# A change to a kernel

A Trainium2 kernel in Tile. Each change is traced through the code before it is run; then its result is given, and at the end why.

## The inputs

From the reference program:

~~~python
D_MODEL = 1024
BATCH = 1
SEQ = 1024
DEPTH = 1
HEAD_DIM = 64
BLK = 128
A_GROUPS = ((128, 1), (512, 4), (2048, 16))
A_HEADS = 4
B_Q_HEADS = 8
B_KV_HEADS = 2
B_WINDOW = 128
C_HEADS = 4
N_BRANCH = 3
NUM_BUCKETS = 32
MAX_DISTANCE = max(w for w, _ in A_GROUPS)
D_FF = 4 * D_MODEL
CONV_WIDTH = 3
EPS = 1e-6
A_WIDTH = A_HEADS * HEAD_DIM
B_WIDTH = B_Q_HEADS * HEAD_DIM
C_WIDTH = C_HEADS * HEAD_DIM
B_GROUP = B_Q_HEADS // B_KV_HEADS
N_A_GROUP_HEADS = len(A_GROUPS) * A_HEADS
N_BIAS_HEADS = N_A_GROUP_HEADS + B_Q_HEADS
A_QKV_COLS = 3 * N_A_GROUP_HEADS * HEAD_DIM
B_Q_COLS = B_WIDTH
B_KV_COLS = 2 * B_KV_HEADS * HEAD_DIM
C_QKV_COLS = 3 * C_WIDTH
GATE_COLS = N_BRANCH * D_MODEL
OFF_B_Q = A_QKV_COLS
OFF_B_KV = OFF_B_Q + B_Q_COLS
OFF_C = OFF_B_KV + B_KV_COLS
OFF_GATE = OFF_C + C_QKV_COLS
IN_COLS = OFF_GATE + GATE_COLS
SCALE = HEAD_DIM ** -0.5
kernel_name = 'hybrid_dilated_swa_stickbreak_convffn'
_drawn_inputs = setup_inputs
def setup_inputs(seed: int = 0) -> dict:
    key = jax.random.key(seed)
    ks = jax.random.split(key, 17)
    def nrm(k, shape, scale):
        return jax.random.normal(k, shape, jnp.float32) * scale
    def gain(k):
        return 1.0 + nrm(k, (DEPTH, D_MODEL), 0.1)
    return {
        'x': nrm(ks[0], (BATCH, SEQ, D_MODEL), 1.0),
        'rel_bias': nrm(ks[1], (NUM_BUCKETS, N_BIAS_HEADS), 0.5),
        'attn_pre_norm': gain(ks[2]),
        'w_in': nrm(ks[3], (DEPTH, D_MODEL, IN_COLS), D_MODEL ** -0.5),
        'b_gate': nrm(ks[4], (DEPTH, N_BRANCH, D_MODEL), 0.1),
        'sinks': nrm(ks[5], (DEPTH, B_Q_HEADS), 0.5),
        'w_br_a': nrm(ks[6], (DEPTH, A_WIDTH, D_MODEL), A_WIDTH ** -0.5),
        'w_br_b': nrm(ks[7], (DEPTH, B_WIDTH, D_MODEL), B_WIDTH ** -0.5),
        'w_br_c': nrm(ks[8], (DEPTH, C_WIDTH, D_MODEL), C_WIDTH ** -0.5),
        'w_out': nrm(ks[9], (DEPTH, D_MODEL, D_MODEL), D_MODEL ** -0.5),
        'attn_post_norm': gain(ks[10]),
        'ffn_pre_norm': gain(ks[11]),
        'w_up': nrm(ks[12], (DEPTH, D_MODEL, 2 * D_FF), D_MODEL ** -0.5),
        'conv_w': nrm(ks[13], (DEPTH, CONV_WIDTH, 2 * D_FF), CONV_WIDTH ** -0.5),
        'conv_b': nrm(ks[14], (DEPTH, 2 * D_FF), 0.02),
        'w_down': nrm(ks[15], (DEPTH, D_FF, D_MODEL), D_FF ** -0.5),
        'ffn_post_norm': gain(ks[16]),
    }
def setup_inputs(seed=0):
    import zlib
    import numpy as np
    out = dict(_drawn_inputs(seed))
    spreads = {}
    factors = {'sinks': 8.0, 'conv_b': 3.48}
    for name, (base, spread) in spreads.items():
        noise = np.random.default_rng([zlib.crc32(name.encode()), seed]).standard_normal(out[name].shape)
        drawn = base * np.exp(spread * noise) if base else spread * noise
        out[name] = __import__('jax').numpy.asarray(drawn.astype(out[name].dtype))
    for name, factor in factors.items():
        out[name] = (out[name] * factor).astype(out[name].dtype)
    return out
~~~

## The kernel

This version passes the check below. Parts that the changes do not touch are left out, as marked.

~~~python
import math
from contextlib import ExitStack
import numpy as np
import concourse.bass as bass
import concourse.tile as tile
from concourse import mybir
from concourse._compat import with_exitstack
F32 = mybir.dt.float32
F32R = mybir.dt.float32r
BF16 = mybir.dt.bfloat16
AF = mybir.ActivationFunctionType
ALU = mybir.AluOpType
PSUM = bass.MemoryType.PSUM
DRAM = bass.MemoryType.DRAM
P = 128
T = 1024
D = 1024
KT = D // P
DFF = 4096
NB = T // P
EPS = 1e-6
SCALE = 0.125
# ... lines 23 to 30 left out
C_NEG, C_L, C_NL, C_ID, C_SEL = 0, 128, 256, 384, 512
NQK = 21
# ... lines 33 to 61 left out
def decoder_kernel(ctx, tc, x, rel_bias, attn_pre, w_in, b_gate, sinks, w_br_a, w_br_b, w_br_c,
# ... lines 63 to 68 left out
    const = ctx.enter_context(tc.tile_pool(name="const", bufs=1))
    mb = ExitStack()
    mbuf = mb.enter_context(tc.tile_pool(name="mbuf", bufs=1))
    scratch = ctx.enter_context(tc.tile_pool(name="scratch", bufs=1, space=DRAM))
# ... lines 73 to 75 left out
    ident = const.tile([P, P], F32, name="ident")
# ... lines 77 to 81 left out
    qk_d = scratch.tile([NQK, 2, P, T], F32, name="qk_d")
    v_d = scratch.tile([9, P, NB, P], F32, name="v_d")
# ... lines 84 to 86 left out
    def dram_bc(v):
        return bass.AP(v.tensor, v.offset, [[0, P], [1, v.shape[-1]]])
    def rstd_of(pool, ss, tag):
        ms = pool.tile([P, 1], F32, tag=tag + "m", name="ms", bufs=4)
        nc.vector.tensor_scalar(ms, ss, 1.0 / D, EPS, op0=ALU.mult, op1=ALU.add)
        rs = pool.tile([P, 1], F32, tag=tag + "r", name="rs", bufs=4)
        nc.gpsimd.tensor_tensor(rs, ms, half[:, 0:1], op=ALU.pow)
        return rs
    def split(hi, lo, src, scale=1.0):
        nc.scalar.activation(hi, src, AF.Copy, scale=scale)
# ... lines 97 to 100 left out
    def sub(o, a, b):
        nc.vector.tensor_tensor(o, a, b, op=ALU.subtract)
    def add(o, a, b):
        nc.vector.tensor_tensor(o, a, b, op=ALU.add)
    PASSES = ((0, 0), (0, 1), (1, 0))
    def mm3_steps(ps, st, mv, nk, start=True, stop=True, **kw):
# ... lines 107 to 113 left out
        for _ in mm3_steps(*args, **kw):
            pass
    def tok(n):
        return slice(512 * n, 512 * n + 512)
# ... lines 118 to 154 left out
    class Strassen:
# ... lines 156 to 158 left out
        def mv(self, name):
# ... lines 160 to 163 left out
        def weights(self):
            if len(self.raw) == len(self.got):
                self.load()
            self.got.append(weights_first(self.raw[len(self.got)]))
# ... lines 168 to 176 left out
        def products(self, f, ug, uv):
# ... lines 178 to 180 left out
            mm3(a, W["P6"], self.mv("T2"), 4, **CH)
            nc.scalar.copy(ug[:, tok(1)], a)
            c = self.bank_b("st_c")
            mm3(c, W["P5"], self.mv("T1"), 4)
            nc.scalar.copy(uv[:, tok(1)], c)
            mm3(a, W["P7"], self.mv("T3"), 4, **CH)
            add(uv[:, tok(1)], uv[:, tok(1)], a)
            mm3(c, W["P3"], self.mv("22"), 4, **CH)
            add(ug[:, tok(1)], ug[:, tok(1)], c)
            mm3(a, W["P4"], self.mv("T4"), 4, **CH)
            nc.scalar.copy(uv[:, tok(0)], a)
        def products_begin(self, f, ug, uv):
            W, (a, b) = self.got[f], self.begun[f]
            c, d = self.bank_b("st_c"), self.bank_d("st_d")
            mm3(c, W["P5"], self.mv("T1"), 4)
            mm3(d, W["P3"], self.mv("22"), 4)
            nc.scalar.copy(ug[:, tok(0)], a)
            add(ug[:, tok(0)], ug[:, tok(0)], b)
            mm3(a, W["P6"], self.mv("T2"), 4, **CH)
            nc.scalar.copy(ug[:, tok(1)], a)
            add(ug[:, tok(1)], ug[:, tok(1)], c)
            add(ug[:, tok(1)], ug[:, tok(1)], d)
            nc.scalar.copy(uv[:, tok(1)], c)
            mm3(a, W["P7"], self.mv("T3"), 4, **CH)
            add(uv[:, tok(1)], uv[:, tok(1)], a)
            mm3(a, W["P4"], self.mv("T4"), 4, **CH)
            nc.scalar.copy(uv[:, tok(0)], a)
        def run(self, ubuf, last=None):
            n = len(self.pairs)
            for f in range(n):
# ... lines 211 to 216 left out
                if f + 2 < n:
                    self.weights()
# ... lines 219 to 221 left out
    def operand(S, hbuf, name):
        pool, tag = {"T2": (hbuf, "HA"), "T1": (hbuf, "HB"), "T3": (hbuf, "HC"),
                     "T4": (mbuf, "WP"), "22": (mbuf, "M1")}[name]
        S.B[name] = pool.tile([P, 2, 4, 512], F32R, tag=tag, name="b" + name)
    def operand_build(S, hfs, ks, cols):
        f11, f21 = hfs[0][:, ks, cols], hfs[0][:, slice(4 + ks.start, 4 + ks.stop), cols]
        f12, f22 = hfs[1][:, ks, cols], hfs[1][:, slice(4 + ks.start, 4 + ks.stop), cols]
        def put_b(name, src):
            split(S.B[name][:, 0, ks, cols], S.B[name][:, 1, ks, cols], src)
        def t1():
            nc.gpsimd.tensor_tensor(f11, f12, f11, op=ALU.subtract)
            put_b("T1", f11)
        def t23():
            nc.gpsimd.tensor_tensor(f12, f22, f12, op=ALU.subtract)
            put_b("22", f22)
            sub(f11, f22, f11)
            put_b("T2", f11)
            put_b("T3", f12)
        def t4():
            sub(f21, f21, f11)
            put_b("T4", f21)
        return t1, t23, t4
    p1a = ExitStack()
    hbuf = p1a.enter_context(tc.tile_pool(name="hbuf", bufs=1))
# ... lines 246 to 260 stand in the diff
    pairs = [(QA + 2 * g + p, KA + 2 * g + p) for p in range(2) for g in range(3)]
    pairs += [(QB, QB + 1), (QB + 2, QB + 3), (QC, KC), (QC + 1, KC + 1)]
    pairs += [(VA + 2 * g, VA + 2 * g + 1) for g in range(3)] + [(VC, VC + 1), (KB, VB)]
    pairs += [(GT + 2 * i, GT + 2 * i + 1) for i in range(12)]
    proj = Strassen(w_in, pairs, lambda name: pse.tile([P, 512], F32, tag="e", name=name), bank_z)
    proj.wb = wb
    xts = [(hbuf if n == 0 else mbuf).tile([P, 4, D], F32, tag="HA" if n == 0 else "WP", name=f"x{n}") for n in range(2)]
    xts = [xts[tt // 4][:, tt % 4, :] for tt in range(NB)]
    for tt in range(NB):
# ... lines 270 to 275 left out
    ps = bank_z("ps_g0")
    nc.tensor.transpose(ps[:, :KT], grow, ident[:KT, :KT])
# ... lines 278 to 280 left out
    hfs = [mbuf.tile([P, KT, 512], F32, tag=t, name=f"hf{n}") for n, t in enumerate(("HD", "M0"))]
    def rms(tt):
        ss = wb.tile([P, 1], F32, tag="ss", name="ss", bufs=8)
        nc.scalar.activation(junk[:, tt % 2], xts[tt], AF.Square, accum_out=ss)
        rs = rstd_of(wb, ss, "a")
        nc.vector.tensor_scalar(xts[tt], xts[tt], rs, None, op0=ALU.mult)
    def to_channels(grp, k):
        ps = bank_z("ps_xT")
        for i in range(4):
            nc.tensor.transpose(ps[:, i * P : i * P + P], xts[4 * grp + i][:, k * P : k * P + P], ident)
        nc.scalar.activation(hfs[grp][:, k, :], ps, AF.Copy, scale=g_attn[:, k : k + 1])
    for tt in range(4):
        rms(tt)
    proj.weights()
# ... lines 295 to 301 left out
    proj.weights()
# ... lines 303 to 305 left out
    builds = [operand_build(proj, hfs, slice(k, k + 1), slice(0, 512)) for k in range(4)]
# ... lines 307 to 316 left out
    ubuf = mbuf.tile([P, 2, 2, T], F32, tag="M0", name="ubuf")
# ... lines 318 to 320 left out
    def init_vectors():
        buf = mbuf.tile([P, 4096], F32, tag="HD", name="ibuf")
# ... lines 323 to 356 left out
    QK = [c for pr in pairs for c in pr if c < GT and not (VA <= c < VA + 6 or c == VB or c >= VC)]
    VS = [c for pr in pairs for c in pr if VA <= c < VA + 6 or c == VB or VC <= c < GT]
    hst = {}
    def keep_qk(c, u, r):
        dil = dil_of(c)
        scale = SCALE if QA <= c < KA or QB <= c < KB or QC <= c < KC else 1.0
        hi, lo = (hst["b"][:, r, part, :] for part in range(2))
# ... lines 364 to 366 left out
        nc.scalar.activation(res(hi.bitcast(F32R)), src, AF.Copy, scale=scale)
        if scale == 1.0:
            nc.vector.tensor_tensor(res(lo.bitcast(F32R)), src, res(hi), op=ALU.subtract)
        else:
            nc.vector.scalar_tensor_tensor(res(lo.bitcast(F32R)), src, scale, res(hi), op0=ALU.mult, op1=ALU.subtract)
        nc.gpsimd.dma_start(qk_d[QK.index(c)].rearrange("a p t -> p a t"), hst["b"][:, r])
    def keep_v(c, u, r):
        dil = dil_of(c)
        if T // dil < P:
            by_r = hst["b"][:, r, 1, :]
            nc.scalar.copy(by_r.rearrange("p (r l) -> p r l", r=dil), by_residue(u, dil))
            u, dil = by_r, 1
        v = hst["b"][:, r, 0, :].rearrange("p (i c) -> p i c", i=NB)
        for n in range(2):
            ps = bank_z("ps_v")
            for i in range(4):
                b = 4 * n + i
                r, l = divmod(b * P, T // dil)
                t0 = dil * l + r
                nc.tensor.transpose(ps[:, i * P : i * P + P], u[:, t0 : t0 + dil * (P - 1) + 1 : dil], ident)
            nc.vector.tensor_copy(v[:, 4 * n : 4 * n + 4, :], ps.rearrange("p (i c) -> p i c", i=4))
        nc.gpsimd.dma_start(v_d[VS.index(c)], v)
    def keep(f, us):
        if f in (0, 14):
            hst["b"] = mbuf.tile([P, 2, 2, T], F32, tag="HD", name="hst")
        for r in range(2):
            c, u = pairs[f][r], us[r]
            if c in QK:
                keep_qk(c, u, r)
            elif c in VS:
                keep_v(c, u, r)
            else:
                i = c - GT
                hst["sig"] = nc.scalar.activation(u, u, AF.Sigmoid, bias=bg[:, i : i + 1])
                nc.gpsimd.dma_start(gate_d[i], u)
        if f == 13:
            init_vectors()
    ph1, pr1 = ExitStack(), ExitStack()
    units_up = []
# ... lines 406 to 412 stand in the diff
        off = rep_d.offset + h0 * P * 384 + (255 if own_only else 127)
        nc.sync.dma_start(b[:, :, :w], bass.AP(rep_d.tensor, off, [[383, P], [P * 384, 2], [1, w]]))
        if own_only:
            nc.vector.memset(b[64:128, :, 0:64], NEG)
        return b
    HR = (slice(0, 64), slice(64, 128))
    own_rows = HR
# ... lines 420 to 432 stand in the diff
    def load_k(pool, u, c, heads=(0, 1)):
        u["k"], u["kl"] = [], pool.tile([P, T], F32R, tag="kl", name="kl")
        for hh in range(2):
            if hh == 0 or heads[0] != heads[1]:
                t = pool.tile([P, T], F32R, tag=f"k{hh}", name=f"k{hh}")
                fill_k(t, c, heads[hh])
            u["k"].append(t)
            load_rows(u["kl"][HR[hh]], qk_d[QK.index(c), 1, HR[heads[hh]]])
    def load_v(pool, u, c):
        u["v"] = pool.tile([P, NB, P], F32, tag="v", name="v")
        nc.sync.dma_start(u["v"], v_d[VS.index(c)])
    def load_A(p, g):
        def go(pool, u):
            if "bias" not in u:
                u["bias"] = bias_pair(4 * g + 2 * p, g == 2)
            load_q(pool, u, QA + 2 * g + p)
            load_k(pool, u, KA + 2 * g + p)
            load_v(pool, u, VA + 2 * g + p)
        return go
    def load_B(p):
        def go(pool, u):
            u["bias"] = bias_pair(12 + 2 * p, False)
            load_q(pool, u, QB + p)
            load_k(pool, u, KB, (p // 2, p // 2))
# ... lines 457 to 481 stand in the diff
    psb.close()
# ... lines 483 to 499 stand in the diff
    nc.vector.tensor_copy(tri, cst[:, : 2 * P].rearrange("p (a b) -> p a b", a=2))
    Lm, NLm = tri[:, 0, :], tri[:, 1, :]
    csel = ap.tile([P, 512], F32, tag="s", name="csel", bufs=3)
    nc.sync.dma_start(csel[:64, : 3 * P], consts[:64, C_SEL : C_SEL + 3 * P])
    sel = units_up[0].tile([64, 3, P], F32R, name="sel")
    nc.vector.tensor_copy(sel, csel[:64, : 3 * P].rearrange("p (a b) -> p a b", a=3))
    zeros = units_up[0].tile([P, 512], BF16, name="zeros")
    nc.vector.memset(zeros, 0.0)
    wT = sm.tile([64, 512], F32R, name="wT", bufs=1)
    nc.vector.tensor_copy(wT, zeros[:64])
    o_hl = {}
    def open_o(br, tag, half=0):
        t = mbuf.tile([P, 2, 2, T], F32R, tag=tag, name="o_hl")
        for k in range(2):
            for n in range(2):
# ... lines 515 to 598 stand in the diff
                    i, w = i0 + b, ws[b]
                    mm_qk(z[:, b, :w], hh, q, k, (q, k, kl), slice(i * P, i * P + P), slice((i + 1) * P - w, (i + 1) * P))
                s = ap.tile([P, 2, 2 * P], F32, tag="s", name="s_ab", bufs=3)
                for b in range(2):
                    w = ws[b]
                    boff = 2 * P - w if banded else 0
# ... lines 605 to 613 stand in the diff
            for hh in range(2):
                ps = psd.tile([P, 4, P], F32, tag="d", name="ps_pT")
                slots = [(b, c) for b in range(2) for c in range(ws[b] // P)]
                for n, (b, c) in enumerate(slots):
                    nc.tensor.transpose(ps[:, n, :], prs[hh][:, b, c * P : c * P + P], ident)
                pT = ap.tile([P, 4, P], F32, tag="pT", name="pT")
                nc.vector.tensor_copy(pT[:, : len(slots), :], ps[:, : len(slots), :])
                out_.append(pT)
            return slots, out_
        def values(i0, ws, slots, pTs, o):
            for n, (b, c) in enumerate(slots):
                i, nch = i0 + b, ws[b] // P
                for hh in range(2):
                    nc.tensor.matmul(o[HR[hh], (i % 4) * P : (i % 4) * P + P],
                                     v[:, i - (nch - 1) + c, vcol(hh) : vcol(hh) + 64], pTs[hh][:, n, :],
                                     start=(c == 0), stop=(c == nch - 1))
        live = scores(0)
        yield
        for n in range(4):
            i0 = 2 * n
            nxt = scores(i0 + 2) if n < 3 else None
            yield
# ... lines 636 to 658 stand in the diff
                return
            nr, nl = dil // 2, 512 // dil
            for m in range(2):
                nc.scalar.copy(num[m].rearrange("p (l r) -> p r l", r=dil)[:, n * nr : n * nr + nr, :],
                               o.rearrange("p (r l) -> p r l", r=nr)[:, :, m * nl : m * nl + nl])
# ... lines 664 to 670 stand in the diff
                for r in range(4):
                    nc.gpsimd.dma_start(sd.rearrange("(b a r) s -> r a b s", b=2, r=4)[r],
                                        st[:, 2 * r : 2 * r + 2].rearrange("a b h s -> a b (h s)"))
            else:
                for rr in range(2):
                    nc.gpsimd.dma_start(sd.rearrange("(l i r) s -> r l i s", i=8, r=2)[rr],
# ... lines 677 to 683 stand in the diff
        nc.vector.tensor_tensor(mn, stats[0][:, :, :, 0], stats[1][:, :, :, 0], op=ALU.min)
        nc.vector.tensor_tensor(mn, mn, stats[2][:, :, :, 0], op=ALU.min)
        cg = sm.tile([P, NB, 3, 2], F32, tag="cg", name="cg")
        den = sm.tile([P, NB, 2], F32, tag="den", name="den")
        tmp = sm.tile([P, NB, 2], F32, tag="tmp", name="tmp")
        for g in range(3):
            nc.vector.tensor_tensor(cg[:, :, g, :], mn, stats[g][:, :, :, 0], op=ALU.subtract)
        nc.scalar.activation(cg, cg, AF.Exp)
        for g in range(3):
            d = den if g == 0 else tmp
            nc.vector.tensor_tensor(d, cg[:, :, g, :], stats[g][:, :, :, 1], op=ALU.mult)
            if g > 0:
                nc.vector.tensor_tensor(den, den, tmp, op=ALU.add)
        nc.vector.reciprocal(den, den)
        for g in range(3):
            nc.vector.tensor_tensor(cg[:, :, g, :], cg[:, :, g, :], den, op=ALU.mult)
        yield
        for n in range(2):
            ps = psd.tile([P, 512], F32, tag="d", name="ps_w")
            for i in range(4):
                nc.tensor.transpose(ps[:6, i * P : i * P + P], cg[:, 4 * n + i].rearrange("a g h -> a (g h)"), ident)
            nc.scalar.copy(wT[0:6], ps[:6])
            nc.vector.tensor_tensor(wT[32:38], ps[:6], wT[0:6].bitcast(F32), op=ALU.subtract)
            yield
            ob = ap.tile([P, 512], F32, tag="ob", name="ob", bufs=1)
            for g in range(3):
                pw = psd.tile([P, 512], F32, tag="d", name="pw")
                nc.tensor.matmul(pw, sel[:, g, :], wT, start=True, stop=True)
                if g == 0:
                    nc.vector.tensor_tensor(ob, pw, nums[g][n], op=ALU.mult)
                else:
                    nc.vector.tensor_tensor(nums[g][n], pw, nums[g][n], op=ALU.mult)
                    nc.vector.tensor_tensor(ob, ob, nums[g][n], op=ALU.add)
            put_o(0, p, n, ob)
            yield
    def att_B(p, u):
        kv = p // 2
# ... lines 721 to 744 stand in the diff
    def branch(br, wb, nk, bank, pool, first):
        for d in range(KT):
            raw = wa.tile([P, KT, P], F32, tag="raw", name="wb_raw")[:, :nk]
            nc.sync.dma_start(raw, wb[0][:, d * P : d * P + P].rearrange("(k p) c -> p k c", p=P))
            gates = [pool.tile([P, 512], F32, tag="ab", name="gate", bufs=4) for _ in range(2)]
            for n in range(2):
                nc.sync.dma_start(gates[n], gate_d[br * KT + d, :, tok(n)])
            w = wa.tile([P, 2, 4, P], F32R, tag="hl", name="wb_hl", bufs=4)
            split(w[:, 0, :nk], w[:, 1, :nk], raw)
            for n in range(2):
                pb = bank("ps_b")
                yield from mm3_steps(pb, lambda part, k: w[:, part, k, :],
                                     lambda part, k: o_hl[br, k, n][part], nk)
                dst, gate = merged[n][:, d, :], gates[n]
                if first:
                    nc.vector.tensor_tensor(dst, pb, gate, op=ALU.mult)
                else:
                    nc.vector.tensor_tensor(gate, pb, gate, op=ALU.mult)
# ... lines 763 to 778 stand in the diff
                loads[n + 1](units_up[(n + 1) % 2], states[n + 1])
            side = sides.get(n, iter(()))
            for m, _ in enumerate(atts[n](states[n])):
                if m >= 1:
                    next(side, None)
                yield
# ... lines 785 to 810 stand in the diff
        pass
    ph1.close()
    ps1.close()
    psx.close()
    pr1.close()
    px2 = ExitStack()
    gp = px2.enter_context(tc.tile_pool(name="gp", bufs=4, side="right"))
    pse = ctx.enter_context(tc.tile_pool(name="pse2", bufs=5, space=PSUM))
    def bank_e(name):
        return pse.tile([P, 512], F32, tag="e", name=name)
    hbuf = mb.enter_context(tc.tile_pool(name="hbuf2", bufs=1))
    HT = ("HA", "HB", "HC")
    wo_t = {}
    def load_wo(pool, tag, kp):
        t = pool.tile([P, 2, 2, D], F32R, tag=tag, name=f"wo{kp}")
        for k in range(2):
# ... lines 827 to 831 left out
            yield
        wo_t[kp] = t
    def all_wo():
        for kp in range(1, 4):
            yield from load_wo(hbuf, HT[kp - 1], kp)
    wo = all_wo()
    for n, _ in enumerate(branch(1, w_br_b, 4, bank_d, gp, False)):
        if n % 8 == 7:
            next(wo, None)
    for _ in wo:
        pass
    for _ in load_wo(mbuf, "WP", 0):
        pass
    px2.close()
    b0x = ExitStack()
    b0 = b0x.enter_context(tc.tile_pool(name="b02", bufs=1, side="right"))
# ... lines 848 to 850 left out
    p3 = ExitStack()
    yp = p3.enter_context(tc.tile_pool(name="yp", bufs=2))
    gpost = yp.tile([P, D], F32, name="gpost", bufs=1)
    nc.gpsimd.dma_start(gpost, dram_bc(attn_post))
    gpre = yp.tile([P, D], F32, name="gpre", bufs=1)
    nc.gpsimd.dma_start(gpre, dram_bc(ffn_pre))
    hfs = []
    def out_proj(tt):
        n, i = tt // 4, tt % 4
        cols = slice(i * P, i * P + P)
        m_hl = []
        for kh in range(2):
            t = yp.tile([P, 2, 4, P], F32R, tag="mhl", name="m_hl", bufs=3)
            split(t[:, 0], t[:, 1], merged[n][:, 4 * kh : 4 * kh + 4, cols])
            m_hl.append(t)
        ys = [bank_e("ps_y") for _ in range(2)]
        for c in range(2):
            ks = (2, 3, 4, 5, 6, 7, 0, 1)
            mm3(ys[c], lambda part, k: m_hl[ks[k] // 4][:, part, ks[k] % 4, :],
                lambda part, k: wo_t[ks[k] // 2][:, ks[k] % 2, part, tok(c)], KT)
        return ys
    def residual(tt, ys):
        n, i = tt // 4, tt % 4
        cols = slice(i * P, i * P + P)
        if i == 0:
            hfs.append(mbuf.tile([P, KT, 512], F32, tag="HD" if n == 0 else "M0", name=f"hf{n}"))
# ... lines 877 to 879 left out
        ss = yp.tile([P, 2], F32, tag="ss", name="ss3", bufs=4)
# ... lines 881 to 884 left out
        rs = rstd_of(yp, ss[:, 0:1], "b")
# ... lines 886 to 890 left out
        nc.scalar.activation(y, xt, AF.Square, accum_out=s2)
# ... lines 892 to 914 left out
    for cols in (slice(0, 384), slice(384, 512)):
        for go in operand_build(up, hfs, slice(0, 4), cols):
            go()
        if cols.start == 0:
            p3.close()
            up.wb = wbx.enter_context(tc.tile_pool(name="wb2", bufs=2))
            up.rest(0)
    ubuf = mbuf.tile([P, 2, 2, T], F32, tag="M0", name="ubuf")
    ybuf = mbuf.tile([P, 2, 2, T], F32, tag="HD", name="ybuf")
# ... lines 924 to 936 left out
    def open_p4a():
        b0x.close()
        p4ax.append(ctx.enter_context(tc.tile_pool(name="p4a", bufs=2, side="right")))
# ... lines 940 to 944 left out
    p4 = ctx.enter_context(tc.tile_pool(name="p4", bufs=2))
    NK = NF // 2
# ... lines 947 to 957 left out
    def down_product(banks, make, start, stagger=0):
# ... lines 959 to 966 left out
        for kk in range(0, NK, 2):
# ... lines 968 to 983 left out
        for _ in down_product(*args):
# ... lines 985 to 1012 left out
    def finish(n, m):
        rows = slice((4 * n + m) * P, (4 * n + m + 1) * P)
        parts = [yq[f"{n + 1}{c + 1}"][:, m, :] for c in range(2)]
        ss = p4.tile([P, 2], F32, tag="ss", name="ssf", bufs=4)
# ... lines 1017 to 1019 left out
        order = (0, 1) if n == 0 else (1, 0)
# ... lines 1021 to 1024 left out
        rs = rstd_of(p4, ss[:, 0:1], "f")
# ... lines 1026 to 1039 left out
    for n in "st":
        res.append(p4.tile([P, NK, 512], F32, name=n + "_res", bufs=1))
# ... lines 1042 to 1059 left out
        for _ in finish(0, m):
# ... lines 1061 to 1078 left out
def kernel(**inputs):
# ... lines 1080 to 1082 left out
    consts, onehot = shape_constants()
# ... lines 1084 to 1086 left out
    for name, a in feed.items():
        arrays[f"in_{name}_dram"] = a
        args.append(nc.dram_tensor(f"in_{name}_dram", a.shape, mybir.dt.from_np(a.dtype), kind="ExternalInput").ap())
    for i, (shape, dtype) in enumerate(_OUTS):
        args.append(nc.dram_tensor(f"out_{i}_dram", shape, mybir.dt.from_np(np.dtype(dtype)), kind="ExternalOutput").ap())
# ... lines 1092 to 1095 left out
~~~

## The check

Each version is built for the chip and then run in the instruction-level simulator with its race detector on. The run must end, and the outputs must be finite and agree with the reference within bounds. A version can fail by a data race, a semaphore race, a deadlock, NaN or inf, wrong values, a read of memory that it has not written, or a refusal by the build. The simulator fills memory that was never written with NaN and refuses most reads of bytes that still belong to an earlier tile. Tile gives a tile its slot at its first write; tiles of one tag take their slots in the order in which the code first writes them, while other ready work may be reordered; a deadlock over slots is found when the kernel is built. The race detector takes semaphore waits and drains, with what follows from them, as order. Queue order serves between TensorE's matmuls and transposes, except in the row-tile case below; on another engine it does not order a compute instruction's write after an earlier compute instruction's read, whatever the distance. It also counts as data races, when nothing orders them, two engines on one PSUM bank and 32-partition quadrant, reads included; two matmuls from different row tiles of one tiling mode into one bank and quadrant; and two Pool instructions in which different Q7 cores both read or both write the same 16 partitions, the cores being counted from each operand's start partition. A wait on an engine's compute instruction covers its earlier compute instructions. Most reads of SBUF or PSUM bytes last written under another tensor's name are refused, padding included.

## Change 1, to the kernel above

~~~diff
--- before.py
+++ after.py
@@ -246,15 +246,13 @@
     b0x = ExitStack()
     b0 = b0x.enter_context(tc.tile_pool(name="b0", bufs=1, side="right"))
     psx = ExitStack()
-    psz = psx.enter_context(tc.tile_pool(name="psz", bufs=1, space=PSUM))
+    psz = psx.enter_context(tc.tile_pool(name="psz", bufs=2, space=PSUM))
     psb = ExitStack()
     pse = psb.enter_context(tc.tile_pool(name="pse", bufs=3, space=PSUM))
     wbx = ExitStack()
     wb = wbx.enter_context(tc.tile_pool(name="wb", bufs=2))
-    zn = [0]
     def bank_z(name):
-        zn[0] += 1
-        return psz.tile([P, 512], F32, tag="zy"[zn[0] % 2], name=name)
+        return psz.tile([P, 512], F32, tag="z", name=name)
     QA, KA, VA = OFF_AQ // P, OFF_AK // P, OFF_AV // P
     QB, KB, VB = OFF_BQ // P, OFF_BK // P, OFF_BV // P
     QC, KC, VC, GT = OFF_CQ // P, OFF_CK // P, OFF_CV // P, OFF_G // P
@@ -406,7 +404,7 @@
     def open_first_unit():
         b0x.close()
         units_up.append(pr1.enter_context(tc.tile_pool(name="ua", bufs=1, side="right")))
-        first_unit["bias"] = bias_pair(0, False)
+        first_unit["bias"] = bias_pair(4, False)
     def bias_pair(h0, own_only):
         w = P if own_only else 2 * P
         b = units_up[0].tile([P, 2, 2 * P], F32, tag="bias", name="bias", bufs=2)
@@ -420,13 +418,13 @@
     other_rows = (HR[1], HR[0])
     def load_rows(dst, src):
         nc.sync.dma_start(dst.bitcast(F32), src)
-    def fill_q(ts, c):
+    def fill_q(ts, c, cols=slice(0, T)):
         for hh in range(2):
             for part, rs in enumerate((own_rows[hh], other_rows[hh])):
-                load_rows(ts[hh][rs], qk_d[QK.index(c), part, HR[hh]])
-    def fill_k(t, c, hh):
+                load_rows(ts[hh][rs, cols], qk_d[QK.index(c), part, HR[hh], cols])
+    def fill_k(t, c, hh, cols=slice(0, T)):
         for rs in HR:
-            load_rows(t[rs], qk_d[QK.index(c), 0, HR[hh]])
+            load_rows(t[rs, cols], qk_d[QK.index(c), 0, HR[hh], cols])
     def load_q(pool, u, c):
         u["q"] = [pool.tile([P, T], F32R, tag=f"q{hh}", name=f"q{hh}") for hh in range(2)]
         fill_q(u["q"], c)
@@ -457,25 +455,30 @@
             load_v(pool, u, VB)
         return go
     cu = {}
-    def load_C(p):
+    cu = {}
+    def load_C_qk(p, cols=slice(0, T)):
         if p == 0:
-            cu["qk"] = mbuf.tile([P, 4, T], F32R, tag="M0", name="c_qk")
-            cu["m"] = mbuf.tile([P, 4, T], F32, tag="M1", name="c_m")
-            cu["sp"] = mbuf.tile([P, 2, 2, 2, 512], F32R, tag="HD", name="c_sp")
-            cu["zs"] = cu["m"][:, 2:4].rearrange("p a (b t) -> p a b t", b=2)
-        u = {"q": [cu["qk"][:, hh] for hh in range(2)], "k": [cu["qk"][:, 2 + hh] for hh in range(2)],
-             "kl": ap.tile([P, T], F32R, tag="ckl", name="c_kl", bufs=1), "v": cu["m"][:, 1].rearrange("p (i c) -> p i c", i=NB)}
-        fill_q(u["q"], QC + p)
+            cu["qk"] = mbuf.tile([P, 4, T], F32R, tag="HD", name="c_qk")
+        fill_q([cu["qk"][:, hh] for hh in range(2)], QC + p, cols)
         for hh in range(2):
-            fill_k(u["k"][hh], KC + p, hh)
-            load_rows(u["kl"][HR[hh]], qk_d[QK.index(KC + p), 1, HR[hh]])
-        nc.sync.dma_start(u["v"], v_d[VS.index(VC + p)])
-        return u
+            fill_k(cu["qk"][:, 2 + hh], KC + p, hh, cols)
+    def load_C_rest(p, cols=slice(0, T)):
+        if p == 0:
+            cu["kl"] = mbuf.tile([P, 8, 512], F32R, tag="M0", name="c_kl")
+            cu["v"] = mbuf.tile([P, 8, 512], F32, tag="M1", name="c_v")
+        kl = cu["kl"][:, 6:8].rearrange("p a t -> p (a t)")
+        for hh in range(2):
+            load_rows(kl[HR[hh], cols], qk_d[QK.index(KC + p), 1, HR[hh], cols])
+        bl = slice(cols.start // P, cols.stop // P)
+        v = cu["v"][:, 6:8].rearrange("p a (i c) -> p (a i) c", c=P)
+        nc.sync.dma_start(v[:, bl], v_d[VS.index(VC + p), :, bl])
+        return dict(q=[cu["qk"][:, hh] for hh in range(2)], k=[cu["qk"][:, 2 + hh] for hh in range(2)], kl=kl, v=v)
     proj.post = keep
     first_unit = {}
     def last():
         open_first_unit()
-        load_A(0, 0)(units_up[0], first_unit)
+        load_A(0, 1)(units_up[0], first_unit)
+        load_C_qk(0)
     proj.run(ubuf, last)
     wbx.close()
     p1a.close()
@@ -483,17 +486,22 @@
     with tc.issue_after(hst["sig"].ins):
         nc.scalar.preload_act_table_set("natural_log_exp_and_others")
     ps1 = ExitStack()
-    pst = ps1.enter_context(tc.tile_pool(name="pst", bufs=2, space=PSUM))
     pso = ps1.enter_context(tc.tile_pool(name="pso", bufs=1, space=PSUM))
     ap = ph1.enter_context(tc.tile_pool(name="att", bufs=2))
     sm = ph1.enter_context(tc.tile_pool(name="small", bufs=2))
     units_up.append(ph1.enter_context(tc.tile_pool(name="ub", bufs=1)))
-    nsink = sm.tile([P, 8], F32, name="nsink", bufs=1)
-    psink = sm.tile([P, 8], F32, name="psink", bufs=1)
-    nc.sync.dma_start(psink, dram_bc(sinks))
-    nc.vector.tensor_scalar(nsink, psink, -1.0, None, op0=ALU.mult)
-    negd = units_up[0].tile([P, P], F32, name="negd")
-    nc.sync.dma_start(negd, consts[:, C_NEG : C_NEG + P])
+    sinks_row = sm.tile([P, 8], F32, name="sinks_row", bufs=1)
+    nc.sync.dma_start(sinks_row, dram_bc(sinks))
+    nsink = sm.tile([P, 8, 2], F32, name="nsink", bufs=1)
+    psink = sm.tile([P, 8, 2], F32, name="psink", bufs=1)
+    for b in range(2):
+        nc.vector.tensor_copy(psink[:, :, b], sinks_row)
+        nc.vector.tensor_scalar(nsink[:, :, b], sinks_row, -1.0, None, op0=ALU.mult)
+    negd = units_up[0].tile([P, 2, P], BF16, name="negd")
+    cneg = ap.tile([P, 512], F32, tag="s", name="cneg", bufs=3)
+    nc.sync.dma_start(cneg[:, :P], consts[:, C_NEG : C_NEG + P])
+    nc.vector.tensor_copy(negd[:, 0, :], ident)
+    nc.vector.tensor_copy(negd[:, 1, :], cneg[:, :P])
     cst = ap.tile([P, 512], F32, tag="s", name="cst", bufs=3)
     nc.sync.dma_start(cst[:, : 2 * P], consts[:, C_L : C_L + 2 * P])
     tri = units_up[0].tile([P, 2, P], F32R, name="tri")
@@ -515,84 +523,80 @@
                 o_hl[br, 2 * half + k, n] = [t[:, k, part, tok(n)] for part in range(2)]
     def put_o(br, k, n, src):
         split(*o_hl[br, k, n], src)
-    def mm_qk(z, hh, st, mv, low, ss, ms):
+    def mm_qk(z, hh, st, mv, low, ss, ms, stop=True):
         q, k, kl, r = *low, HR[hh]
         nc.tensor.matmul(z, st[hh][:, ss], mv[hh][:, ms], start=True, stop=False)
         a, b = (q[hh], kl) if st is q else (kl, q[hh])
-        nc.tensor.matmul(z, a[r, ss], b[r, ms], start=False, stop=True)
+        return nc.tensor.matmul(z, a[r, ss], b[r, ms], start=False, stop=stop)
     def att_C(p, u):
         q, k, kl, v = u["q"], u["k"], u["kl"], u["v"]
-        steps = [(qh, j) for qh in range(2) for j in range(4 * qh + 3, -1, -1)]
-        banks, live = {}, {}
-        def logits(qh, j):
-            diag = j >= 4 * qh
-            c0 = P * (j - 4 * qh) if diag else 0
-            w = 512 - c0
-            out_ = []
-            par = steps.index((qh, j)) % 2
+        steps = [(c, j) for c in range(4) for j in range(2 * c + 1, -1, -1)]
+        banks = {}
+        def two(t):
+            return t.rearrange("p (h t) -> p h t", h=2)
+        def logits(n):
+            c, j = steps[n]
+            c0 = P if j == 2 * c + 1 else 0
+            z = two(bank_z("z_c"))
+            order = ExitStack()
             for hh in range(2):
-                z = psz.tile([P, 512], F32, tag="z", name="z_c")
-                mm_qk(z[:, :w], hh, k, q, (q, k, kl), slice(j * P, j * P + P),
-                      slice(512 * qh + c0, 512 * qh + 512))
-                zs = cu["zs"][:, par, hh]
-                d0 = 0
-                if diag:
-                    nc.vector.tensor_tensor(zs[:, :P], z[:, :P], negd, op=ALU.add)
-                    d0 = P
-                if w > d0:
-                    nc.vector.tensor_copy(zs[:, d0:w], z[:, d0:w])
-                ab = ap.tile([P, 512], F32, tag="ab", name="ab", bufs=4)
-                nc.scalar.activation(ab[:, :w], zs[:, :w], AF.Abs)
-                nc.scalar.activation(ab[:, :w], ab[:, :w], AF.Exp, scale=-1.0)
-                nc.scalar.activation(ab[:, :w], ab[:, :w], AF.Ln, bias=1.0)
-                nc.vector.scalar_tensor_tensor(ab[:, :w], zs[:, :w], 0.0, ab[:, :w], op0=ALU.max, op1=ALU.add)
-                parts = [cu["sp"][:, par, hh, n] for n in range(2)]
-                nc.gpsimd.tensor_copy(parts[0][:, :w], ab[:, :w])
-                nc.gpsimd.tensor_tensor(parts[1][:, :w], ab[:, :w], parts[0][:, :w].bitcast(F32), op=ALU.subtract)
-                out_.append((zs, parts))
-            return c0, w, out_
-        def weights(qh, j, c0, w, items):
-            if j == 4 * qh + 3:
-                o = pso.tile([P, 512], F32, tag="o", name="o_c")
-                nc.tensor.matmul(o, zeros[:, :P], zeros, start=True, stop=False)
-                cums = [pst.tile([P, 512], F32, tag="t", name="cum") for _ in range(2)]
-                for cum in cums:
-                    nc.tensor.matmul(cum, zeros[:, :P], zeros, start=True, stop=True)
-                banks[qh] = (o, cums)
-            o, cums = banks[qh]
+                with order.pop_all():
+                    i = mm_qk(z[:, hh, c0:], hh, k, q, (q, k, kl), slice(j * P, j * P + P),
+                              slice(256 * c + c0, 256 * c + 256), j < 2 * c)
+                    if j >= 2 * c:
+                        i = nc.tensor.matmul(z[:, hh, c0 : c0 + P], negd[:, 0, :], negd[:, 1, :], start=False, stop=True)
+                order.enter_context(tc.issue_after(i.ins))
+            order.pop_all()
+            ab = two(ap.tile([P, 512], F32, tag="ab", name="ab", bufs=4))[:, :, c0:]
+            sp = [two(cu["kl"][:, 2 * (n % 3) + part])[:, :, c0:] for part in range(2)]
+            z, zs = z[:, :, c0:], two(cu["v"][:, n % 3])[:, :, c0:]
+            nc.vector.tensor_copy(zs, z)
+            z = zs
+            nc.scalar.activation(ab, z, AF.Abs)
+            nc.scalar.activation(ab, ab, AF.Exp, scale=-1.0)
+            nc.scalar.activation(ab, ab, AF.Ln, bias=1.0)
+            nc.vector.scalar_tensor_tensor(ab, z, 0.0, ab, op0=ALU.max, op1=ALU.add)
+            nc.scalar.activation(sp[0], ab, AF.Copy)
+            nc.gpsimd.tensor_tensor(sp[1], ab, sp[0].bitcast(F32), op=ALU.subtract)
+            return c, j, c0, z, sp
+        def weights(n, c, j, c0, z, sp):
+            if j == 2 * c + 1:
+                banks["o"] = pso.tile([P, 512], F32, tag="o", name="o_c")
+                nc.tensor.matmul(banks["o"], zeros[:, :P], zeros, start=True, stop=False)
+                banks["cum"] = two(pso.tile([P, 512], F32, tag="cum", name="cum"))
+                nc.tensor.matmul(banks["cum"], zeros[:, :P], zeros, start=True, stop=True)
+            cum, w = banks["cum"][:, :, c0:], z
+            for part in sp:
+                nc.tensor.matmul(cum, Lm, part, start=False, stop=True, skip_group_check=True)
+            sub(w, z, cum)
+            nc.scalar.activation(w, w, AF.Exp)
+            return w
+        def carry(n, c, j, c0, z, sp, w):
+            o, cum = banks["o"], banks["cum"][:, :, c0:]
+            if j > 0:
+                for part in sp:
+                    nc.tensor.matmul(cum, NLm, part, start=False, stop=True, skip_group_check=True)
             for hh in range(2):
-                zs, parts = items[hh]
-                for part in parts:
-                    nc.tensor.matmul(cums[hh][:, c0:], Lm, part[:, :w], start=False, stop=True, skip_group_check=True)
-                nc.vector.tensor_tensor(zs[:, :w], zs[:, :w], cums[hh][:, c0:], op=ALU.subtract)
-                nc.scalar.activation(zs[:, :w], zs[:, :w], AF.Exp)
-        def carry(qh, j, c0, w, items):
-            o, cums = banks[qh]
-            if j > 0:
-                for hh in range(2):
-                    for part in items[hh][1]:
-                        nc.tensor.matmul(cums[hh][:, c0:], NLm, part[:, :w], start=False, stop=True, skip_group_check=True)
-            for hh in range(2):
-                nc.tensor.matmul(o[HR[hh], c0:], v[:, j, HR[hh]], items[hh][0][:, :w], start=False, stop=(j == 0))
+                nc.tensor.matmul(o[HR[hh], c0:256], v[:, j, HR[hh]], w[:, hh], start=False, stop=(j == 0))
             if j == 0:
-                ob = ap.tile([P, 512], F32, tag="oc", name="oc", bufs=4)
-                nc.scalar.copy(ob, o)
-                o_c.append((p, qh, ob))
-        live = logits(*steps[0])
+                if c % 2 == 0:
+                    o_c.append((p, c // 2, ap.tile([P, 512], F32, tag="oc", name="oc", bufs=4)))
+                nc.scalar.copy(o_c[-1][2][:, 256 * (c % 2) : 256 * (c % 2) + 256], o[:, :256])
+        live = logits(0)
         yield
-        for n, st in enumerate(steps):
-            nxt = logits(*steps[n + 1]) if n + 1 < len(steps) else None
+        for n in range(len(steps)):
+            nxt = logits(n + 1) if n + 1 < len(steps) else None
             yield
-            weights(*st, *live)
+            w = weights(n, *live)
             yield
-            carry(*st, *live)
+            carry(n, *live, w)
             live = nxt
     o_c = []
     def att_AB(u, vcol, bias, banded, own, negm, soften, done):
         q, k, kl, v = u["q"], u["k"], u["kl"], u["v"]
         def scores(i0):
             ws = [P if own(i) else 2 * P for i in (i0, i0 + 1)]
-            prs = []
+            ss = []
             for hh in range(2):
                 z = psd.tile([P, 2, 2 * P], F32, tag="d", name="z_ab")
                 for b in range(2):
@@ -605,9 +609,9 @@
                     nc.vector.tensor_tensor_reduce(
                         out=s[:, b, :w], in0=z[:, b, :w], in1=bias[:, hh, boff : boff + w], scale=-1.0,
                         scalar=3.0e38, op0=ALU.add, op1=ALU.min, accum_out=negm(hh, i0 + b))
-                pr = ap.tile([P, 2, 2 * P], F32, tag="e", name="pr", bufs=4)
-                soften(hh, i0, s, pr, ws)
-                prs.append(pr)
+                ss.append(s)
+            prs = [ap.tile([P, 2, 2 * P], F32, tag="e", name="pr", bufs=4) for _ in range(2)]
+            soften(i0, ss, prs, ws)
             return ws, prs
         def transposed(ws, prs):
             out_ = []
@@ -636,23 +640,23 @@
             slots, pTs = transposed(*live)
             yield
             if n % 2 == 0:
-                o = psz.tile([P, 512], F32, tag="y", name="o_ab")
+                o = pso.tile([P, 512], F32, tag="oab", name="o_ab")
             values(i0, live[0], slots, pTs, o)
             if n % 2 == 1:
                 done(n // 2, o)
             live = nxt
-    a_state = {0: ([], []), 1: ([], [])}
+    a_state = {0: ({}, {}), 1: ({}, {})}
     def att_A(p, g, u):
         dil = A_DIL[g]
         stats, nums = a_state[p]
         bias = u["bias"]
         num = [ap.tile([P, 512], F32, tag="x", name="num", bufs=8) for _ in range(2)]
         st = sm.tile([P, NB, 2, 2], F32, tag="st", name="st", bufs=4)
-        def soften(hh, i0, s, pr, ws):
-            for b in range(2):
-                w = ws[b]
-                nc.scalar.activation(pr[:, b, :w], s[:, b, :w], AF.Exp, scale=-1.0,
-                                     bias=st[:, i0 + b, hh, 0:1], accum_out=st[:, i0 + b, hh, 1:2])
+        def soften(i0, ss, prs, ws):
+            for hh in range(2):
+                for b, w in enumerate(ws):
+                    nc.scalar.activation(prs[hh][:, b, :w], ss[hh][:, b, :w], AF.Exp, scale=-1.0,
+                                         bias=st[:, i0 + b, hh, 0:1], accum_out=st[:, i0 + b, hh, 1:2])
         def done(n, o):
             if g == 0:
                 nc.scalar.copy(num[n], o)
@@ -664,7 +668,7 @@
         yield from att_AB(u, lambda hh: 64 * hh, bias, g != 2,
                           lambda i: g == 2 or (g == 1 and i % 2 == 0) or i == 0,
                           lambda hh, i: st[:, i, hh, 0:1], soften, done)
-        nums.append(num)
+        nums[g] = num
         if g > 0:
             sd = scratch.tile([T, 4], F32, name=f"sd{p}{g}")
             if g == 1:
@@ -677,7 +681,7 @@
                                         st[64 * rr : 64 * rr + 64].rearrange("l i h s -> l i (h s)"))
             st = sm.tile([P, NB, 2, 2], F32, tag="stn", name="stn")
             nc.gpsimd.dma_start(st.rearrange("a i h s -> a i (h s)"), sd.rearrange("(i a) s -> a i s", a=P))
-        stats.append(st)
+        stats[g] = st
     def combine(p):
         stats, nums = a_state[p]
         mn = sm.tile([P, NB, 2], F32, tag="mn", name="mn")
@@ -721,24 +725,26 @@
         bias = u["bias"]
         nms = {}
         def negm(hh, i):
-            if i % 2 == 0:
-                nms[hh] = sm.tile([P, 2], F32, tag="nm", name="nm", bufs=4)
-            return nms[hh][:, i % 2 : i % 2 + 1]
-        def soften(hh, i0, s, pr, ws):
-            h, nm = 2 * p + hh, nms[hh]
-            nc.vector.tensor_scalar(nm, nm, nsink[:, h : h + 1], None, op0=ALU.min)
-            es = sm.tile([P, 2], F32, tag="es", name="es", bufs=4)
-            nc.scalar.activation(es, nm, AF.Exp, bias=psink[:, h : h + 1])
-            l = sm.tile([P, 2], F32, tag="l", name="l", bufs=4)
-            for b in range(2):
-                w = ws[b]
-                nc.scalar.activation(pr[:, b, :w], s[:, b, :w], AF.Exp, scale=-1.0,
-                                     bias=nm[:, b : b + 1], accum_out=l[:, b : b + 1])
-            nc.vector.tensor_tensor(l, l, es, op=ALU.add)
+            if hh == 0 and i % 2 == 0:
+                nms["n"] = sm.tile([P, 2, 2], F32, tag="nm", name="nm", bufs=4)
+            return nms["n"][:, hh, i % 2 : i % 2 + 1]
+        def soften(i0, ss, prs, ws):
+            nm, h = nms["n"], slice(2 * p, 2 * p + 2)
+            nc.vector.tensor_tensor(nm, nm, nsink[:, h], op=ALU.min)
+            es = sm.tile([P, 2, 2], F32, tag="es", name="es", bufs=4)
+            add(es, nm, psink[:, h])
+            nc.scalar.activation(es, es, AF.Exp)
+            l = sm.tile([P, 2, 2], F32, tag="l", name="l", bufs=4)
+            for hh in range(2):
+                for b, w in enumerate(ws):
+                    nc.scalar.activation(prs[hh][:, b, :w], ss[hh][:, b, :w], AF.Exp, scale=-1.0,
+                                         bias=nm[:, hh, b : b + 1], accum_out=l[:, hh, b : b + 1])
+            add(l, l, es)
             nc.vector.reciprocal(l, l)
-            for b in range(2):
-                w = ws[b]
-                nc.vector.tensor_scalar(pr[:, b, :w], pr[:, b, :w], l[:, b : b + 1], None, op0=ALU.mult)
+            for hh in range(2):
+                for b, w in enumerate(ws):
+                    pr = prs[hh][:, b, :w]
+                    nc.scalar.activation(pr, pr, AF.Copy, scale=l[:, hh, b : b + 1])
         yield from att_AB(u, lambda hh: 64 * kv, bias, True, lambda i: i == 0,
                           negm, soften, lambda n, o: put_o(1, p, n, o))
     merged = []
@@ -763,16 +769,17 @@
                     nc.gpsimd.tensor_tensor(dst, dst, gate, op=ALU.add)
     def bank_d(name):
         return psd.tile([P, 512], F32, tag="d", name=name)
-    def bank_c(name):
-        return pst.tile([P, 512], F32, tag="t", name=name)
     open_o(0, "WP")
     states = [first_unit] + [{} for _ in range(9)]
-    loads = [load_A(p, g) for p in range(2) for g in range(3)] + [load_B(p) for p in range(4)]
-    atts = [lambda u, p=p, g=g: att_A(p, g, u) for p in range(2) for g in range(3)]
+    loads = [load_A(p, g) for p in range(2) for g in (1, 2, 0)] + [load_B(p) for p in range(4)]
+    atts = [lambda u, p=p, g=g: att_A(p, g, u) for p in range(2) for g in (1, 2, 0)]
     atts += [lambda u, p=p: att_B(p, u) for p in range(4)]
     def stream_C():
-        for p in range(2):
-            yield from att_C(p, load_C(p))
+        yield from att_C(0, load_C_rest(0))
+        for n in range(2):
+            load_C_qk(1, tok(n))
+            u = load_C_rest(1, tok(n))
+        yield from att_C(1, u)
     def stream(units, sides):
         for n in units:
             if n + 1 < len(loads):
@@ -785,26 +792,29 @@
             for _ in side:
                 pass
     sc = stream_C()
-    for _ in stream(range(6), {3: combine(0)}):
-        next(sc, None)
+    next(sc)
+    late = {3: combine(0), 6: combine(1)}
+    for m, _ in enumerate(stream(range(6), late)):
+        for _ in range(2 if m > 1 else 1):
+            next(sc, None)
     for _ in sc:
-        pass
-    for _ in combine(1):
         pass
     merged += [mbuf.tile([P, KT, 512], F32, tag=f"M{n}", name=f"merged{n}") for n in range(2)]
     open_o(1, "HD")
-    for p, qh, ob in o_c:
-        o_hl[2, p, qh] = [ap.tile([P, 512], F32R, tag="x", name="oc_hl", bufs=8) for _ in range(2)]
-        put_o(2, p, qh, ob)
-    fill = branch(0, w_br_a, 2, bank_c, ap, True)
-    for m, _ in enumerate(stream(range(6, 8), {})):
-        for _ in range(2):
+    fill = iter(())
+    for m, _ in enumerate(stream(range(6, 8), late)):
+        if m == 6:
+            for p, qh, ob in o_c:
+                o_hl[2, p, qh] = [ap.tile([P, 512], F32R, tag="x", name="oc_hl", bufs=8) for _ in range(2)]
+                put_o(2, p, qh, ob)
+            fill = branch(0, w_br_a, 2, bank_z, ap, True)
+        for _ in range(3):
             next(fill, None)
     for _ in fill:
         pass
     open_o(1, "WP", 1)
-    fill = branch(2, w_br_c, 2, bank_c, ap, False)
-    for m, _ in enumerate(stream(range(8, 10), {})):
+    fill = branch(2, w_br_c, 2, bank_z, ap, False)
+    for m, _ in enumerate(stream(range(8, 10), late)):
         for _ in range(2):
             next(fill, None)
     for _ in fill:
~~~

### Trace

1. Hunks in order.
- `psz`: tags "z" and "y" become one tag "z" with 2 slots, still 2 banks.
- First unit's bias: heads 4, 5.
- `fill_q`, `fill_k` gain `cols`.
- `load_C` splits: `c_qk` on HD, `c_kl` on M0, `c_v` on M1; `load_C_qk(0)` moves into `last()`.
- `pst` removed; `nsink`, `psink` become [P, 8, 2]; `negd` becomes bf16 (ident, mask) through `cneg`.
- `mm_qk` gains `stop`; `att_C` works on 256-query chunks, both heads in one bank; `pso` gets "o", "cum".
- `soften` takes both heads; `o_ab` moves to `pso` "oab"; `nums`, `stats` become dicts.
- `att_B` softmax batched.
- Unit order (1, 2, 0); `bank_c` becomes `bank_z`; `combine(1)` moves beside unit 6; `put_o(2, …)` moves to m == 6.

2. PSUM count. Before: `psz` 2, `pst` 2, `pso` 1. After: `psz` 2, `pso` 3. The same 5 banks; the line opening `psd` is left out.

3. Unit indices. `load_A(0, 1)` would call `bias_pair(4 * g + 2 * p, g == 2)`, which is (4, False), equal to the preloaded bias; `atts[0]` is `att_A(0, 1)`. `combine` reads `stats[g]` by key, and keys 1, 2, 0 exist after unit 2 (p = 0) and unit 5 (p = 1). `load_C_qk(0)` reads `qk_d` for QC, KC, written at pair 8. Indices agree.

4. HD order. `hst` (reopened at f = 14, pair (KB, VB)), then `c_qk`, then `open_o(1, "HD")`, first written in unit 6 after `for _ in sc`. `c_qk` is 4·1024·4 = 16 KiB, the size of `hst`. `hst` releases after its DMAs out at f = 14, which need nothing from `c_qk`. No cycle.

5. M0, M1. `c_kl` and `c_v` are 8·512·4 = 16 KiB, as the tiles they replace. `sp` uses rows 2·(n % 3) + part = 0..5, `kl` rows 6:8; `zs` rows 0..2, `v` rows 6:8. Step n + 1 writes slot (n + 1) % 3 while step n is live: n = 0 gives 1 and 0, n = 18 gives 1 and 0. p = 1 restarts at slot 0 after p = 0 ended at slot 19 % 3 = 1. Every read is sliced `c0:`, as the write was. `tok(0)` gives `bl` = 0:4, `tok(1)` 4:8, so `v` is reloaded whole.

6. Logits indices. 20 steps. n = 0: c = 0, j = 1, c0 = 128; keys 128:256, queries 128:256, mask on `z[:, hh, 128:256]`. n = 1: j = 0, queries 0:256, mask on columns 0:128. n = 4: c = 1, j = 1 < 2, no mask, `stop` true. n = 19: c = 3, j = 0. The mask adds identᵀ·NEG, the old `negd` at [key, query]; both operands are bf16. The value of that constant is left out.

7. Written bits in `z`. Head 1's `start=True` clears the bits of the whole bank. The Trainium skill, "PSUM — Partial Sum Buffer", states that such a matmul clears bits over the bank but leaves data. Head 0's group is complete in issue order before it, enforced by `tc.issue_after(i.ins)`, so its data survives. Values hold if the matmuls complete in that order.

8. Do different row tiles write one bank? The sequence into the bank `z_c` for a step:
- a0: `st[0][:, ss]`, 128 rows, columns c0:256.
- b0: `a[r, ss]`, r = 0:64, a 64-row tile at row 0.
- mask0, 128 rows, only if j ≥ 2c.
- a1: 128 rows, columns 256 + c0:512.
- b1: r = 64:128, a 64-row tile at row 64.
- mask1.
Output is on all 128 partitions, so b0 and b1 share every quadrant. The old code took `psz.tile(..., tag="z", name="z_c")` inside the `hh` loop: one slot, but head 1's tile waited on the release of head 0's, after the VectorE reads, which wait on b0. That semaphore chain goes with the removed block. In `att_AB`, `z` is still one tile per `hh`.

9. What orders b1 after b0 now? `tc.issue_after` gives an issue-order edge, no semaphore. b0 writes columns c0:256 and b1 columns 256 + c0:512. The check takes queue order between TensorE instructions except across row tiles, and counts two matmuls from different row tiles of one tiling mode into one bank and quadrant as a race. The same PSUM page of the Trainium skill says different row tiles may not access one bank at once and that software must synchronise them. b0 and b1 are both 64-row tiles with 128 output columns: one mode.

10. Does a1 between them close it? a1 is a full-array matmul. Queue order holds from b0 to a1 and from a1 to b1 if a full-array matmul is not counted as another row tile of the 64-row mode. The check names semaphore waits and drains "with what follows from them" as order, and lists the row-tile pair as a race of its own. Whether an intervening full-array matmul separates the pair is not stated; the Trainium skill does not say. No printed wait on b0 precedes b1: the first reader, `nc.vector.tensor_copy(zs, z)`, comes after both. Operand waits of a1 and b1 are on DMA loads. The suspicion stays open and arises at n = 0 (with mask0 and a1 between) and at n = 4 (only a1 between).

11. `cum`. The zero matmul writes `two(...)`, 512 columns in one bank, setting all bits; `Lm`, `NLm` matmuls accumulate with F32R on both sides, over 2×(256 − c0) columns. `sub(w, z, cum)` has one PSUM input. `sp[0]` is written by ScalarE as F32R, the form of `split`; GpSimd reads `ab` and `sp[0]` from SBUF at partition 0.

12. `o`. Zero-opened over 512 columns, written in 0:256 by column tiles `HR[hh]`, copied from `o[:, :256]`. c = 0, 1 fill `oc` tile 0, c = 2, 3 tile 1; 4 tiles in 4 slots.

13. `att_B`. `nm` [P, 2, 2] is written for all (hh, b) before `soften`; `nsink[:, h]` is [P, 2, 2] by head, then b. `es` = exp(nm + sink) with nm ≤ −sink, bounded by 1.

14. Slots. Tag "s" (3): two `ss` live per `scores`, released by that `soften`. Tag "e" (4): live and next, 2 each. Tag "x" (8): six `num` of p = 0, two of unit 3, the rest after `combine(0)`. `combine(1)` yields 5 times, advanced from m = 1, and finishes issuing by m = 5, so at m == 6 its six slots release; four `o_c` entries need 8 tiles, all free. `o_hl[0, 1, n]` exists before `branch(0)` starts. Tag "ab" gates follow `att_C`.

15. Weighing. Indices, slots and values close in steps 2 to 7 and 11 to 14. The open item is steps 8 to 10: b0 and b1 write one bank from row tiles 0 and 64 with only issue order between them, on every step. If the full-array a1 counts as a separator the version passes; by the rule as stated a PSUM race at the first `logits` is the likelier outcome.

Verdict before the run: it fails with a data race (chance of passing: 42 in 100).

### Result

The version failed with a data race.

~~~text
PsumBankConflict: PSUM bank conflict (core 0): PE WRITE(z_c_4071) and the earlier PE WRITE(z_c_4071) both use PSUM bank 4, partitions 0-31, and nothing orders them: the earlier instruction is PE instruction #2438 and engine PE is only synchronized with PE instructions through #2437. PSUM collision: two Tensor Engine matmuls from different row tiles (stationary operands at SBUF partitions 0 and 64, tiling mode 64x128) write the same PSUM bank quadrant (partitions 0-127 and 0-127) without ordering. The PE array runs different row tiles of one tiling mode concurrently; on trn2 this is NRT error 1004 (PSUM_COLLISION) at 4 or more fp32 columns per matmul and silently wrong sums at 1-2 columns.
Prior Instruction I-4073 :  PE Matmult wait:S[DMAHW4_49]>=208 out=[dt.float32@z_c_4071_set+128:[[512, 128], [1, 128]]] in=[dt.float32r@c_qk_3943_set+128:[[4096, 64], [1, 128]], dt.float32r@c_kl_4066_set+3200:[[4096, 64], [1, 128]]] start_tensor_calc=False stop_tensor_calc=False tile_size=(64, 128) tile_position=(0, 0) 
Current Instruction I-4076 :  PE Matmult wait:S[DMAHW5_49]>=208 out=[dt.float32@z_c_4071_set+384:[[512, 128], [1, 128]]] in=[dt.float32r@c_qk_3943_set+263296:[[4096, 64], [1, 128]], dt.float32r@c_kl_4066_set+265344:[[4096, 64], [1, 128]]] start_tensor_calc=False stop_tensor_calc=False tile_size=(64, 128) tile_position=(64, 0) 
~~~

## Trying a fix

Steps 8 to 10 found this. I-4073 is b0 of n = 0 (rows 0, `z_c` column 128), I-4076 is b1 (rows 64, column 384); PE #2438 is b0, ordered only through #2437. The full-array a1 between separates nothing. A repair must keep row tiles out of the shared bank: full-array low products.

~~~diff
--- before.py
+++ after.py
@@ -467,7 +467,8 @@
             cu["kl"] = mbuf.tile([P, 8, 512], F32R, tag="M0", name="c_kl")
             cu["v"] = mbuf.tile([P, 8, 512], F32, tag="M1", name="c_v")
-        kl = cu["kl"][:, 6:8].rearrange("p a t -> p (a t)")
+        kl = [cu["kl"][:, 4 + 2 * hh : 6 + 2 * hh].rearrange("p a t -> p (a t)") for hh in range(2)]
         for hh in range(2):
-            load_rows(kl[HR[hh], cols], qk_d[QK.index(KC + p), 1, HR[hh], cols])
+            for rs in HR:
+                load_rows(kl[hh][rs, cols], qk_d[QK.index(KC + p), 1, HR[hh], cols])
         bl = slice(cols.start // P, cols.stop // P)
         v = cu["v"][:, 6:8].rearrange("p a (i c) -> p (a i) c", c=P)
@@ -524,6 +525,6 @@
     def put_o(br, k, n, src):
         split(*o_hl[br, k, n], src)
-    def mm_qk(z, hh, st, mv, low, ss, ms, stop=True):
-        q, k, kl, r = *low, HR[hh]
+    def mm_qk(z, hh, st, mv, low, ss, ms, stop=True, rows=HR):
+        q, k, kl, r = *low, rows[hh]
         nc.tensor.matmul(z, st[hh][:, ss], mv[hh][:, ms], start=True, stop=False)
         a, b = (q[hh], kl) if st is q else (kl, q[hh])
@@ -542,6 +543,6 @@
             for hh in range(2):
                 with order.pop_all():
-                    i = mm_qk(z[:, hh, c0:], hh, k, q, (q, k, kl), slice(j * P, j * P + P),
-                              slice(256 * c + c0, 256 * c + 256), j < 2 * c)
+                    i = mm_qk(z[:, hh, c0:], hh, k, q, (q, k, kl[hh]), slice(j * P, j * P + P),
+                              slice(256 * c + c0, 256 * c + 256), j < 2 * c, (slice(0, P), slice(0, P)))
                     if j >= 2 * c:
                         i = nc.tensor.matmul(z[:, hh, c0 : c0 + P], negd[:, 0, :], negd[:, 1, :], start=False, stop=True)
@@ -549,5 +550,5 @@
             order.pop_all()
             ab = two(ap.tile([P, 512], F32, tag="ab", name="ab", bufs=4))[:, :, c0:]
-            sp = [two(cu["kl"][:, 2 * (n % 3) + part])[:, :, c0:] for part in range(2)]
+            sp = [two(cu["kl"][:, 2 * (n % 2) + part])[:, :, c0:] for part in range(2)]
             z, zs = z[:, :, c0:], two(cu["v"][:, n % 3])[:, :, c0:]
             nc.vector.tensor_copy(zs, z)
~~~

Each head's low key part fills both row halves, so b0 and b1 span 128 rows and add only the true k_lo·q_lo term. Rows 4:6 and 6:8 of `c_kl` hold the heads; `sp` keeps rows 0:4 in two slots, enough because carry(n) precedes logits(n + 2). No memory is added, and `att_AB` keeps one bank per head. The remaining risk is a fault hidden behind the first `logits`, in the new order of units or the rotations. Chance of passing: 75 in 100.

The patched version passed the check.

The run confirms that 128-row low products clear the race and that no other fault shows in the check; the patched version was not run on a chip. It cures the fault. It gives up the third `sp` slot: step n + 2 waits for `carry` of step n. Each `load_C_rest` issues two more loads. "A repair must keep row tiles out of the shared bank" is too strong, since a semaphore wait between b0 and b1 also serves. Full-array low products are not the only way to keep them out either: a bank per head does so too. "Separates nothing" holds for the check.

## Why change 1 failed

The rule is in the message and in the Trainium skill, "PSUM — Partial Sum Buffer": different row tiles of one tiling mode may not write one bank quadrant unsynchronised. Before the change, one slot of tag "z" held a separate `z_c` for each head, so head 1's tile waited for the release of head 0's. `tc.issue_after` gives queue order only.

Message and skill agree that such an overlap gives error 1004 on trn2. Whether the full-array matmuls issued between b0 and b1 prevent the overlap on a chip is open; not run.

The trace in hindsight. Steps 8 to 10 decided it, and steps 8 and 9 hold. The result settles step 10's doubt for the checker: the matmuls issued between b0 and b1 do not separate them, and the race arises at n = 0.

Step 2 rested on the left-out `psd` line and step 6 on the left-out mask constant; both said so. The trace named no second fault, and the patched version showed none.

To carry over. When a change packs two outputs that had separate PSUM tiles into one bank, list the start partition and row count of each matmul's operands. Matmuls from two row tiles of one tiling mode that write the same quadrant of one bank need a semaphore wait or a drain between them, or a change that ends the pairing, such as separate banks or full-array operands in their place; issue order, even with full-array matmuls in between, does not satisfy the check.
